# A change to a kernel

A Trainium2 kernel in Tile. Each change is traced through the code before it is run; then its result is given, and at the end why.

## The inputs

From the reference program:

~~~python
D_MODEL = 1024
BATCH = 1
SEQ = 256
DEPTH = 2
GRID_W = 64
CTX_LEN = 256
D_MIX = D_MODEL
N_HEADS_MLA = 8
QK_NOPE_DIM = 64
QK_ROPE_DIM = 32
QK_HEAD_DIM = QK_NOPE_DIM + QK_ROPE_DIM
V_HEAD_DIM = 64
Q_LORA_RANK = 384
KV_LORA_RANK = 256
D_ATTN = N_HEADS_MLA * V_HEAD_DIM
D_CONV = D_MIX // 4
CONV_WIDTH = 31
D_POOL = D_MIX // 4
POOL_WINDOWS = (2, 4, 8, 16)
POOL_GROUP_DIM = D_POOL // len(POOL_WINDOWS)
ROPE_THETA = 10000.0
Q_BLOCK = 128
OFF_Q = 0
OFF_KV = OFF_Q + Q_LORA_RANK
OFF_KR = OFF_KV + KV_LORA_RANK
OFF_CONV = OFF_KR + QK_ROPE_DIM
OFF_POOL = OFF_CONV + 2 * D_CONV
D_IN = OFF_POOL + D_POOL
N_GROUPS = 4
EXPERTS_PER_GROUP = 8
N_EXPERTS = N_GROUPS * EXPERTS_PER_GROUP
TOP_K_IN_GROUP = 2
D_EXPERT = D_MODEL // 4
LN_EPS = 1e-5
RMS_EPS = 1e-6
DEEPNORM_ALPHA = (2 * DEPTH) ** 0.25
DEEPNORM_BETA = (8 * DEPTH) ** -0.25
kernel_name = "hymba_mla_conformer_pool_hmoe_diffusion_trunk"
~~~

The reference program's inputs, by name, type and shape:

~~~text
x: float32 [1, 256, 1024]
c: float32 [1, 1024]
ctx: float32 [1, 256, 1024]
c_ctx: float32 [1024]
w_ada: float32 [2, 1024, 6144]
b_ada: float32 [2, 6144]
w_in: float32 [2, 1024, 1440]
g_q: float32 [2, 384]
w_uq: float32 [2, 384, 768]
g_kv: float32 [2, 256]
w_ukv: float32 [2, 256, 1024]
conv_w: float32 [2, 31, 256]
conv_b: float32 [2, 256]
conv_ln_g: float32 [2, 256]
conv_ln_b: float32 [2, 256]
pool_w: float32 [2, 4, 64, 64]
pool_scale: float32 [2, 256]
w_out: float32 [2, 1024, 1024]
ln1_g: float32 [2, 1024]
ln1_b: float32 [2, 1024]
w_router_group: float32 [2, 1024, 4]
b_router_group: float32 [2, 4]
w_router_expert: float32 [2, 1024, 32]
b_router_expert: float32 [2, 32]
w_gate: float32 [2, 32, 1024, 256]
w_up: float32 [2, 32, 1024, 256]
w_down: float32 [2, 32, 256, 1024]
ln2_g: float32 [2, 1024]
ln2_b: float32 [2, 1024]
~~~

## The kernel

This version passes the check below. Parts that the changes do not touch are left out, as marked.

~~~python
import math
from contextlib import ExitStack
import concourse.bass as bass
import concourse.tile as tile
from concourse import mybir
from concourse.bass import ds
from concourse._compat import with_exitstack
FT = mybir.dt.float32
FR = mybir.dt.float32r
BF = mybir.dt.bfloat16
I32 = mybir.dt.int32
AF = mybir.ActivationFunctionType
OP = mybir.AluOpType
AX = mybir.AxisListType
D = 1024
L = 2
E = 32
NG, EG = 4, 8
H = 8
DE = 256
LN_EPS, RMS_EPS = 1e-5, 1e-6
ALPHA = (2 * L) ** 0.25
QSCALE = 1.0 / math.sqrt(96.0)
CAP = 64
RING = 6
FILL = ((0, 1, 1, 1, 1, 3), (4, 0, 0, 0))
PA = (0, 1)
VP = (4, 7, 9)
@with_exitstack
def trunk(ctx: ExitStack, tc: tile.TileContext, a, out, dbg=None, cap=CAP):
    nc = tc.nc
    V, S, G, T = nc.vector, nc.scalar, nc.gpsimd, nc.tensor
    MP = bass.MemoryType.PSUM
    def dump(name, ap):
        if dbg is not None and name in dbg:
            nc.gpsimd.dma_start(dbg[name], ap)
    per = ctx.enter_context(tc.tile_pool(name="per", bufs=1))
    ring = ctx.enter_context(tc.tile_pool(name="ring", bufs=RING))
    dr = ctx.enter_context(tc.tile_pool(name="dr", bufs=1, space=bass.MemoryType.DRAM))
    plan = []
    def ada_src(l, sec):
        w = a["w_ada"][l, :, sec * D:(sec + 1) * D].rearrange("(p j) c -> p j c", j=8)
        for jp in range(4):
            plan.append((("ada", l, sec, jp), w[:, 2 * jp:2 * jp + 2, :], (2, D)))
    def in_src(l):
        w = a["w_in"][l].rearrange("(p j) c -> p j c", j=8)
        for n, c0 in (("a", 672), ("g", 928), ("p", 1184)):
            plan.append(((n, l), w[:, :, c0:c0 + 256], (8, 256)))
    def inq_src(l):
        w = a["w_in"][l].rearrange("(p j) c -> p j c", j=8)
        for h in range(2):
            plan.append((("q", l, h), w[:, 4 * h:4 * h + 4, 0:384], (4, 384)))
    def ink_src(l):
        w = a["w_in"][l].rearrange("(p j) c -> p j c", j=8)
        for h in range(2):
            plan.append((("k", l, h), w[:, 4 * h:4 * h + 4, 384:672], (4, 288)))
    def uq_src(l):
        w = a["uq"][l].rearrange("(p j) c -> p j c", j=3)
        for h in range(2):
            plan.append((("uq", l, h), w[:, :, 512 * h:512 * h + 512], (3, 512)))
    def ukv_src(l):
        plan.append((("ukv", l), a["w_ukv"][l].rearrange("(p j) c -> p j c", j=2), (2, 1024)))
    def out_src(l):
        w = a["w_out"][l].rearrange("(b p) c -> p b c", p=128)
        for hf in range(2):
            for bb in (1, 0):
                plan.append((("out", l, hf, bb), w[:, 4 * bb:4 * bb + 4, 512 * hf:512 * hf + 512], (4, 512)))
    def exp_src(l):
        for i in range(E // 2):
            for nm, src in (("wg", "w_gate"), ("wu", "w_up")):
                for s in range(2):
                    plan.append(((nm, l, 2 * i + s),
                                 a[src][l, 2 * i + s].rearrange("(p j) c -> p j c", j=8), (8, 256)))
            for s in range(2):
                plan.append((("wd", l, 2 * i + s),
                             a["w_down"][l, 2 * i + s].rearrange("(p j) c -> p j c", j=2), (2, 1024)))
# ... lines 77 to 94 left out
    issued, done_n, live = [0], [0], {}
    turn, spare = [0], []
    def pump():
        while issued[0] < len(plan) and issued[0] < done_n[0] + RING + len(spare):
# ... lines 99 to 106 left out
            else:
                t = ring.tile([128, 2048], FT, tag="ring", name="ring")
# ... lines 109 to 112 left out
    def get(key):
        assert key in live, key
        return live[key]
    def done(key):
        assert plan[done_n[0]][0] == key, (key, plan[done_n[0]][0])
        del live[key]
        done_n[0] += 1
        pump()
    cpk = per.tile([128, 17], FT, name="cpk")
# ... lines 122 to 124 left out
    x = per.tile([128, 4, D], FT, name="x")
    cst = per.tile([128, 1154], FT, name="cst")
    def first_loads():
        for t in range(4):
            nc.sync.dma_start(x[:, t, :], a["x" if t < 2 else "ctx"][0, 128 * (t % 2):128 * (t % 2) + 128, :])
# ... lines 130 to 134 left out
    def small(l):
        rw = per.tile([128, 4, 256], FT, tag="rpack", name="rpack")
        nc.scalar.dma_start(rw, a["rpack"][l])
        pk = per.tile([128, 655], FT, tag="ppack", name="ppack")
        nc.scalar.dma_start(pk, a["ppack"][l])
        P = {"gq": pk[:, 0:3], "gkv": pk[:, 3:5], "prm": pk[:, 5:75].rearrange("p (b k) -> p b k", b=2),
             "plw": pk[:, 75:331].rearrange("p (b c) -> p b c", b=2),
             "wr": pk[:, 331:619].rearrange("p (j c) -> p j c", j=8), "brb": pk[:, 619:655], "rows": rw}
        return P
    iot = per.tile([128, 512], FT, name="iot")
    G.iota(iot, pattern=[[1, 512]], base=1, channel_multiplier=0, allow_small_or_imprecise_dtypes=True)
    tokid = per.tile([128, 4], FT, name="tokid")
    G.iota(tokid, pattern=[[128, 4]], base=1, channel_multiplier=1, allow_small_or_imprecise_dtypes=True)
    ident = per.tile([128, 128], FT, name="ident")
    V.tensor_scalar(ident, iot[:, :128], tokid[:, 0:1], None, op0=OP.is_equal)
    identr = per.tile([128, 128], FR, name="identr")
    V.tensor_scalar(identr, iot[:, :128], tokid[:, 0:1], None, op0=OP.is_equal)
    upper = per.tile([128, 128], BF, name="upper")
    V.tensor_scalar(upper, iot[:, :128], tokid[:, 0:1], None, op0=OP.is_gt)
    ones = per.tile([128, 128], BF, name="ones")
    V.memset(ones, 1.0)
    scw = per.tile([128, 8, 38], FT, name="scw")
    V.memset(scw, 0.0)
    sg = per.tile([128, 2, 8], FT, name="sg")
    S.activation(sg, cv, AF.Tanh, scale=0.5)
    V.scalar_tensor_tensor(sg, sg, 1.0, cv, op0=OP.add, op1=OP.mult)
    for s in range(2):
        V.tensor_scalar(scw[:, :, 6 + s], sg[:, s, :], 0.5, None, op0=OP.mult)
    d4 = per.tile([128, 4], FT, name="d4")
    G.iota(d4, pattern=[[-1, 4]], base=4, channel_multiplier=0, allow_small_or_imprecise_dtypes=True)
    d8 = per.tile([128, 8], FT, name="d8")
    G.iota(d8, pattern=[[-1, 8]], base=8, channel_multiplier=0, allow_small_or_imprecise_dtypes=True)
    caps = per.tile([128, 7], FT, name="caps")
    G.iota(caps, pattern=[[cap, 7]], base=cap, channel_multiplier=0, allow_small_or_imprecise_dtypes=True)
    nhalf = per.tile([128, 8], FT, name="nhalf")
    V.memset(nhalf, -0.5)
    def rsqrt(dst, src, n):
        G.tensor_tensor(dst, src, nhalf[:, :n], op=OP.pow)
    def big(tag, shape, dt, name):
        return per.tile(shape, dt, tag=tag, name=name)
    def blocks(tag, n, m, dt, name):
        na = (2048 if tag[0] == "c" else 3072) // m
        out_ = []
        for part, k in (("a", min(n, na)), ("b", n - na)):
            if k > 0:
                t = big(tag + part, [128, k, m], dt, name + part)
                out_ += [t[:, i, :] for i in range(k)]
        return out_
    PLACE = {1: (0, 0), 4: (0, 1), 2: (0, 2), 5: (0, 3), 0: (1, 0), 3: (1, 1)}
# ... lines 184 to 186 left out
    def ada_mm(l, sec, ps, j0, j1):
        k = PLACE[sec][1]
        for jq in range(j0, j1):
            w = get(("ada", l, sec, jq))
            for jj in range(2):
                j = 2 * jq + jj
                for q in range(4):
                    T.matmul(ps[32 * q:32 * q + 32, :256], scw[:, j, 6 - 2 * k:38 - 2 * k],
                             w[:, jj, q * 256:q * 256 + 256], start=(j == 0), stop=(j == 7),
                             skip_group_check=True, tile_position=(0, 32 * q))
            done(("ada", l, sec, jq))
    def ada_add(l, sec, ps):
        kind = PLACE[sec][0]
        if (l, kind) not in raw:
            raw[l, kind] = per.tile([128, 256], FT, name=f"raw{l}{kind}")
            V.tensor_copy(raw[l, kind], ps[:, :256])
        else:
            V.tensor_tensor(raw[l, kind], raw[l, kind], ps[:, :256], op=OP.add)
    def ada(l, sec, psum):
        ps = psum()
        ada_mm(l, sec, ps, 0, 4)
        ada_add(l, sec, ps)
    def ada_scales(l, rows, e):
        A = per.tile([128, 256], FT, tag="Arow", name="Arow", bufs=1)
        e.tensor_tensor(A, raw[l, 0], rows[:, 0, :], op=OP.add)
        e.tensor_scalar(A, A, onecol, None, op0=OP.add)
        e.tensor_tensor(A, A, rows[:, 2, :], op=OP.mult)
        return A
    def ada_rows(l, rows):
        A = per.tile([128, 256], FT, tag="Arow", name="Arow", bufs=1)
        B = per.tile([128, 256], FT, tag="Brow", name="Brow", bufs=1)
        V.scalar_tensor_tensor(A, raw[l, 0], onecol, rows[:, 0, :], op0=OP.add, op1=OP.add)
        V.tensor_tensor(B, A, rows[:, 3, :], op=OP.mult)
        V.tensor_tensor(B, B, raw[l, 1], op=OP.add)
        V.tensor_tensor(B, B, rows[:, 1, :], op=OP.add)
        V.tensor_tensor(A, A, rows[:, 2, :], op=OP.mult)
        return A, B
    def ada_channels(A, B):
        out_ = []
        for src in (A, B):
            t = per.tile([128, 8, 32], FT, tag="chan", name="chan", bufs=2)
            V.transpose(t, src.rearrange("p (pl j) -> p j pl", j=8))
            out_.append(t)
        return out_
    def row_split(r, pool):
        hi = pool.tile([128, 256], FR, tag="rhl", name="rh", bufs=2)
        lo = pool.tile([128, 256], FR, tag="rhl", name="rl", bufs=2)
        S.activation(hi, r, AF.Copy)
        V.tensor_tensor(lo, r, hi.bitcast(FT), op=OP.subtract)
        return hi, lo
    def bcast(ps, hl, r, q0, nq):
        for q in range(nq):
            sel = identr[:, 32 * (q0 + q) + r:32 * (q0 + q) + r + 1].to_broadcast([128, 128])
            for k in range(2):
                T.matmul(ps[:, q * 256:q * 256 + 256], sel, hl[k], start=(k == 0), stop=(k == 1),
                         skip_group_check=True)
    def row_to_all(dst, src, r, q0, nq):
        v = src.rearrange("(q r) c -> r q c", r=32)[r:r + 1, q0:q0 + nq]
        nc.sync.dma_start(dst.rearrange("p (q c) -> p q c", q=nq), v.to_broadcast([128, nq, 256]))
    def stats_chain(st, mv, rstd, nmr):
        V.bn_aggr(mv, st)
        V.tensor_scalar(rstd, mv[:, 1:2], LN_EPS, None, op0=OP.add)
        rsqrt(rstd, rstd, 1)
        V.scalar_tensor_tensor(nmr, mv[:, 0:1], -1.0, rstd, op0=OP.mult, op1=OP.mult)
    def mixing(l, P, norm):
        nq = 4 if l == 0 else 2
        NQ = 128 * nq
        ns = nq // 2
        with ExitStack() as cs:
            sb = cs.enter_context(tc.tile_pool(name=f"A{l}", bufs=1, reuse_waits="tile"))
            pp = cs.enter_context(tc.tile_pool(name=f"PA{l}", bufs=8, space=MP, reuse_waits="tile"))
            def psum():
                return pp.tile([128, 512], FT, tag="p", name="p")
            def t2(dt, n=512):
                return sb.tile([128, n], dt, tag="t2", name="t2", bufs=11)
            def wtile(dt):
                return sb.tile([128, 1024], dt, tag="w", name="w", bufs=4)
            lo_n = [0]
            def wsplit(src, n, eng=None):
                hv, lv = (wtile(FR)[:, :n].rearrange("p (a b) -> p a b", a=src.shape[1]) for _ in range(2))
                h_, l_ = (v if len(src.shape) == 3 else v.rearrange("p a (b c) -> p a b c", b=src.shape[2])
                          for v in (hv, lv))
                S.activation(h_, src, AF.Copy)
                lo_n[0] += 1
                (eng or (V if lo_n[0] % 2 else G)).tensor_tensor(l_, src, h_.bitcast(FT), op=OP.subtract)
                return hv, lv
            def mm3(ps, lh, ll, rh, rl, start, stop):
                T.matmul(ps, lh, rh, start=start, stop=False, skip_group_check=True)
                T.matmul(ps, lh, rl, start=False, stop=False, skip_group_check=True)
                T.matmul(ps, ll, rh, start=False, stop=stop, skip_group_check=True)
# ... lines 277 to 291 left out
            hw = per.tile([128, 2, 33], FT, name="hw", tag="hw")
            V.tensor_scalar(hw[:, :, 0:31], prm[:, :, 0:31], 0.5, None, op0=OP.mult)
            V.tensor_scalar(hw[:, :, 31:33], prm[:, :, 32:34], 0.5, None, op0=OP.mult)
            A_, B_ = ada_rows(l, rows)
# ... lines 296 to 324 left out
            def proj_block(src, c):
                wh, wl = wsplit(src[:, :, c * 128:(c + 1) * 128], 1024)
                ps = psum()
                for j in range(8):
                    T.matmul(ps[:, :NQ], wh[:, j, :], hTh[j][:, :NQ], start=(j == 0), stop=False)
                    T.matmul(ps[:, :NQ], wh[:, j, :], hTl[j][:, :NQ], start=False, stop=False)
                    T.matmul(ps[:, :NQ], wl[:, j, :], hTh[j][:, :NQ], start=False, stop=(j == 7))
                return ps
# ... lines 333 to 352 left out
            def conv_taps(b, k0, k1):
                acc = accs[b][:, :NQ].rearrange("p (s c) -> p s c", c=256)
                for k in range(k0, k1):
                    uk = us[b][:, k:k + 542].rearrange("p (s c) -> p s c", c=271)[:, :ns, :256]
                    if k == 0:
                        V.tensor_scalar(acc, uk, hw[:, b, 0:1], prm[:, b, 31:32], op0=OP.mult, op1=OP.add)
                    else:
                        V.scalar_tensor_tensor(acc, uk, hw[:, b, k:k + 1], acc, op0=OP.mult, op1=OP.add)
            pus = [pu_[:, b, :544] for b in range(2)]
            W = 544 if l == 0 else 272
# ... lines 363 to 413 left out
            def rms_T(pss, width, nj, g, dst=None):
                nb = len(pss)
                ss = sb.tile([128, 4], FT, tag="ss", name="ss", bufs=2)
# ... lines 417 to 441 left out
            kr = sb.tile([128, 4, 32], FT, tag="kr", name="kr")
# ... lines 443 to 469 left out
            kt2 = sb.tile([128, 4, 512], FT, tag="kt2", name="kt2")
            KT = [cv1[1][:, 512 * k:512 + 512 * k] for k in range(4)] + [kt2[:, k, :] for k in range(4)]
            QT = [cv0[k][:, o + NQ * e:o + NQ * e + NQ] for k, o in ((1, 0), (0, 1024), (0, 0), (1, 1024))
# ... lines 473 to 486 left out
            def k_pair(hp):
                ps = psum()
                cols = slice(128 * hp, 128 * hp + 128)
                for j in range(2):
                    for n, (x1, x2) in enumerate(((wkh, kT[j][0]), (wkh, kT[j][1]), (wkl, kT[j][0]))):
                        T.matmul(ps, x1[:, j, cols], x2, start=(j == 0 and n == 0), stop=(j == 1 and n == 2))
                S.activation(KT[2 * hp][0:64, :], ps[0:64, :], AF.Copy)
                V.tensor_copy(KT[2 * hp + 1][64:128, :], ps[64:128, :])
# ... lines 495 to 519 left out
            cst = sb.tile([128, 4, 6], FT, tag="cst", name="cst")
            cmv = sb.tile([128, 4, 2], FT, tag="cmv", name="cmv")
            crs = sb.tile([128, 4], FT, tag="crs", name="crs")
# ... lines 523 to 552 left out
            PS, PN, PT = {}, {}, {}
            sm = sb.tile([128, 8, 3, 4], FT, tag="sm", name="sm")
# ... lines 555 to 646 left out
            def bc_row(src, r, dst=None):
                tl = dst or [t2(FT) for _ in range(2)]
                for hf in range(2):
                    row_to_all(tl[hf], src, r, 2 * hf, 2)
                return tl
            def to_dram(r, nm):
                d = dr.tile([128, 256], FT, tag=nm, name=nm)
                nc.sync.dma_start(d, r)
                return d
            wrs, brs = [], []
            def router(A_, B_):
                cA, cB = ada_channels(A_, B_)
                wb = sb.tile([128, ns, 324], FT, tag="wb", name="wb")
# ... lines 660 to 673 left out
            for h in range(H):
# ... lines 675 to 687 left out
                if h == 5:
                    A_, B_ = ada_rows(l, rows)
# ... lines 690 to 699 left out
            if ns == 2:
                dB = to_dram(B_, "dB")
                kt2 = sb.tile([128, 4, 512], FT, tag="kt2", name="kt2")
                ga = [bc_row(dA, SC2 + s, [kt2[:, 2 * s + k, :] for k in range(2)]) for s in range(ns)]
                be = [bc_row(dB, SC2 + s) for s in range(ns)]
            st = sb.tile([128, 4, 2, 6], FT, tag="st", name="st")
# ... lines 706 to 719 left out
            lg = per.tile([128, 4, 36], FT, tag="lg", name="lg")
            h2_, hT_ = (blocks(b, nq, D, FT, "hn") for b in ("b0", "b1"))
            def exact(t):
                h2 = x[:, t, :]
                if ns == 2:
                    h2 = h2_[t]
                    for hf in range(2):
                        cols = slice(hf * 512, (hf + 1) * 512)
                        V.tensor_tensor(h2[:, cols], x[:, t, cols], ga[t // 2][hf], op=OP.mult)
                        (G if t in PA else V).tensor_tensor(h2[:, cols], h2[:, cols], be[t // 2][hf], op=OP.add)
                S.activation(h2h[t], h2, AF.Copy)
                (G if t % 2 else V).tensor_tensor(h2l[t], h2, h2h[t].bitcast(FT), op=OP.subtract)
            for t in range(nq):
                mv = sb.tile([128, 4], FT, tag="mv", name="mv", bufs=4)
                stats_chain(st[:, t], mv[:, 0:2], mv[:, 2:3], mv[:, 3:4])
                S.activation(x[:, t, :], x[:, t, :], AF.Identity, bias=mv[:, 3:4], scale=mv[:, 2:3])
            todo = [(1, s_, j) for s_ in ((1, 0) if l == 0 else (5,)) for j in range(4)]
            held = {}
            def fill_ada(n):
                for _ in range(min(n, len(todo))):
                    l_, s_, j = todo.pop(0)
                    if j == 0:
                        held[s_] = psum()
                    ada_mm(l_, s_, held[s_], j, j + 1)
            fill_ada(FILL[l][0])
            for t in range(nq):
                hT = hT_[t]
                for c in range(2):
                    ps = psum()
                    for k in range(4):
                        T.transpose(ps[:, k * 128:(k + 1) * 128], x[:, t, 4 * c + k::8], ident)
                    o = hT[:, 512 * c:512 * c + 512]
                    S.activation(o, ps, AF.Copy)
                fill_ada(FILL[l][1 + t])
                ps = psum()
                for j in range(8):
                    T.matmul(ps[:, :36], hT[:, 128 * j:128 * j + 128], wrs[t // 2][:, j, :],
                             start=(j == 0), stop=False)
                T.matmul(ps[:, :36], ident[:ns, t // 2:t // 2 + 1].to_broadcast([ns, 128]), brs[0],
                         start=False, stop=True)
                V.tensor_copy(lg[:, t, :], ps[:, :36])
            fill_ada(FILL[l][-1])
            for t in range(nq):
                exact(t)
            nb = nq
            scr, so = t2(FT), [0]
            def rt(shape, nm):
                n = math.prod(shape)
                v = scr[:, so[0]:so[0] + n]
                so[0] += n
                if len(shape) == 2:
                    v = v.rearrange("p (a b) -> p a b", a=shape[0])
                elif len(shape) == 3:
                    v = v.rearrange("p (a b c) -> p a b c", a=shape[0], b=shape[1])
                return v
            def keep_(shape, nm, dt=FT):
                return per.tile([128] + shape, dt, tag=f"r_{nm}", name=nm)
            gl = lg[:, :nb, 0:4]
            el = lg[:, :nb, 4:36].rearrange("p b (g e) -> p b g e", g=4)
            r1 = rt([nb, 1], "r1")
            gs = rt([nb, 4], "gs")
            eq4 = rt([nb, 4], "eq4")
            g1h = rt([nb, 4], "g1h")
            psel = rt([nb, 1], "psel")
            V.tensor_reduce(r1[:, :, 0], gl, op=OP.max, axis=AX.X)
            V.tensor_tensor(gs, gl, r1.to_broadcast([128, nb, 4]), op=OP.subtract)
            V.scalar_tensor_tensor(eq4, gs, 0.0, d4[:, None, :].to_broadcast([128, nb, 4]), op0=OP.is_equal, op1=OP.mult)
            S.activation(gs, gs, AF.Exp)
            V.tensor_reduce(r1[:, :, 0], eq4, op=OP.max, axis=AX.X)
            V.tensor_tensor(g1h, eq4, r1.to_broadcast([128, nb, 4]), op=OP.is_equal)
            e84 = rt([nb, 8, 4], "e84")
            e8 = rt([nb, 8], "e8")
            V.tensor_tensor(e84, el.rearrange("p b g e -> p b e g"),
                            g1h[:, :, None, :].to_broadcast([128, nb, 8, 4]), op=OP.mult)
            V.tensor_reduce(e8, e84, op=OP.add, axis=AX.X)
            V.tensor_reduce(psel[:, :, 0], gs, op=OP.add, axis=AX.X)
            V.reciprocal(psel[:, :, 0], psel[:, :, 0])
            o, m = [], []
            d8b = d8[:, None, :].to_broadcast([128, nb, 8])
            for k in range(2):
                mk = rt([nb, 1], f"m{k}")
                ok = rt([nb, 8], f"o{k}")
                rk = rt([nb, 1], f"rk{k}")
                V.tensor_reduce(mk[:, :, 0], e8, op=OP.max, axis=AX.X)
                V.tensor_tensor(ok, e8, mk.to_broadcast([128, nb, 8]), op=OP.is_equal)
                V.tensor_tensor(ok, ok, d8b, op=OP.mult)
                V.tensor_reduce(rk[:, :, 0], ok, op=OP.max, axis=AX.X)
                V.tensor_tensor(ok, ok, rk.to_broadcast([128, nb, 8]), op=OP.is_equal)
                if k == 0:
                    V.scalar_tensor_tensor(e8, ok, -3.0e38, e8, op0=OP.mult, op1=OP.add)
                o.append(ok)
                m.append(mk)
            m8 = rt([nb, 8], "m8")
            V.tensor_tensor(m8, o[0], o[1], op=OP.add)
            g1b = g1h[:, :, :, None].to_broadcast([128, nb, 4, 8])
            Mf = t2(BF)[:, :nb * 32].rearrange("p (b g e) -> p b g e", b=nb, g=4)
            V.tensor_tensor(Mf, g1b, m8[:, :, None, :].to_broadcast([128, nb, 4, 8]), op=OP.mult)
            Mv = Mf.rearrange("p b g e -> p b (g e)")
            ps = psum()
            for t in range(nb):
                T.matmul(ps[:, t * 32:(t + 1) * 32], upper, Mv[:, t, :], start=True, stop=(t == 0),
                         skip_group_check=True)
                for t_ in range(t):
                    T.matmul(ps[:, t * 32:(t + 1) * 32], ones, Mv[:, t_, :], start=False, stop=(t_ == t - 1),
                             skip_group_check=True)
            for t in range(nb):
                T.matmul(ps[:, 128:160], ones, Mv[:, t, :], start=(t == 0), stop=(t == nb - 1),
                         skip_group_check=True)
            pos = keep_([nb, 32], "pos")
            V.scalar_tensor_tensor(pos, ps[:, :nb * 32].rearrange("p (b e) -> p b e", b=nb), 1.0, Mv,
                                   op0=OP.add, op1=OP.mult)
            cnt = keep_([32], "cnt")
            V.tensor_copy(cnt, ps[:, 128:160])
            dm = rt([nb, 1], "dm")
            w1 = rt([nb, 1], "w1")
            w2 = rt([nb, 1], "w2")
            V.tensor_tensor(dm, m[1], m[0], op=OP.subtract)
            S.activation(dm, dm, AF.Exp)
            V.tensor_scalar(w1, dm, 1.0, None, op0=OP.add)
            V.reciprocal(w1, w1)
            V.tensor_tensor(w1, w1, psel, op=OP.mult)
            V.tensor_tensor(w2, dm, w1, op=OP.mult)
            c8 = rt([nb, 8], "c8")
            c8b = rt([nb, 8], "c8b")
            G.tensor_tensor(c8, o[0], w1.to_broadcast([128, nb, 8]), op=OP.mult)
            G.tensor_tensor(c8b, o[1], w2.to_broadcast([128, nb, 8]), op=OP.mult)
            G.tensor_tensor(c8, c8, c8b, op=OP.add)
            G.tensor_scalar(c8, c8, 0.5, None, op0=OP.mult)
            C = keep_([nb, 4, 8], "C")
            G.tensor_tensor(C, g1b, c8[:, :, None, :].to_broadcast([128, nb, 4, 8]), op=OP.mult)
            info = keep_([nb, 16, 6], "info", FR)
            Cp = C.rearrange("p b g (i s) -> p b (g i) s", s=2)
            G.tensor_copy(info[:, :, :, 0], tokid[:, :nb, None].to_broadcast([128, nb, 16]))
            G.tensor_copy(info[:, :, :, 5], tokid[:, :nb, None].to_broadcast([128, nb, 16]))
            G.tensor_copy(info[:, :, :, 1:3], Cp)
            G.tensor_tensor(info[:, :, :, 3:5], Cp, info[:, :, :, 1:3].bitcast(FT), op=OP.subtract)
            dump(f"C{l}", C.rearrange("p b g e -> p b (g e)"))
            dump(f"pos{l}", pos)
            fill_ada(8)
            for s_ in held:
                ada_add(1, s_, held[s_])
            dump(f"lg{l}", lg[:, :nq, :])
        return h2h, h2l, (cA, cB), pos, cnt, C, info
    def moe(l, P, h2h, h2l, mod, pos, cnt, C, info):
        rows = P["rows"]
        last = l == L - 1
        nb = 4 if l == 0 else 2
        ns = nb // 2
        with ExitStack() as cs:
            sb = cs.enter_context(tc.tile_pool(name=f"M{l}", bufs=1, reuse_waits="tile"))
            pp = cs.enter_context(tc.tile_pool(name=f"PM{l}", bufs=1, space=MP, reuse_waits="tile"))
            def pbank(tag):
                return pp.tile([128, 512], FT, tag=tag, name=tag, bufs=2)
            def psm():
                return pp.tile([128, 512], FT, tag="sm", name="sm", bufs=1)
            def rt(shape, nm, dt=FT):
                return sb.tile([128] + shape, dt, tag=f"r_{nm}", name=nm)
            def bc_rows(hl, r, scale=1.0, dst=None):
                if dst is None:
                    dst = sb.tile([128, D], FT, tag="lnb", name="lnb", bufs=2)
                for hf in range(2):
                    ps = pbank("d")
                    bcast(ps, hl, r, 2 * hf, 2)
                    S.activation(dst[:, hf * 512:(hf + 1) * 512], ps, AF.Copy, scale=scale)
                return dst
            O_h, O_l = (big(b + "a", [128, 3, D], FR, "O") for b in ("b0", "b1"))
            xt_ = sb.tile([128, 8, 256], FT, tag="xt", name="xt")
            XTS = ([xt_[:, 0:4, :], xt_[:, 4:8, :]],
                   [big(b + "b", [128, 4, 256], FT, "xt") for b in ("b0", "b1")])
            GT, IW, XT, O = {}, {}, {}, {}
            def onehot(posv, n, tag="g"):
                g = sb.tile([128, nb, n, 64], FR, tag=tag, name=tag, bufs=1)
                V.tensor_tensor(g, iot[:, None, None, :64].to_broadcast([128, nb, n, 64]),
                                posv[:, :, :, None].to_broadcast([128, nb, n, 64]), op=OP.is_equal)
                return g.rearrange("p b s k -> p b (s k)")
            def slots(key, g, c0, infov):
                pi = psm()
                for t in range(nb):
                    T.matmul(pi[:, :6], g[:, t, c0:c0 + 128], infov[:, t, :], start=(t == 0), stop=(t == nb - 1))
                iw = sb.tile([128, 8], FT, tag="iw", name="iw", bufs=4)
                S.activation(iw[:, :6], pi[:, :6], AF.Copy)
                V.tensor_tensor(iw[0:64, 6:7], iw[0:64, 1:2], iw[0:64, 3:4], op=OP.add)
                V.tensor_tensor(iw[64:128, 6:7], iw[64:128, 2:3], iw[64:128, 4:5], op=OP.add)
                IW[key] = iw
                gt = sb.tile([128, nb * 128], FR, tag="gt", name="gt", bufs=5)
                V.tensor_scalar(gt, iot[:, :nb * 128], iw[:, 0:1], None, op0=OP.is_equal)
                GT[key] = gt
            def gather(key, g, n, part):
                if key != "v":
                    XT[key] = XTS[key % 2]
                ps = pbank("x")
                for jj in range(2):
                    j = 2 * part + jj
                    for t in range(nb):
                        for k, h2 in enumerate((h2h, h2l)):
                            T.matmul(ps[:, jj * 256:jj * 256 + n], h2[t][:, j::8], g[:, t, :n],
                                     start=(t == 0 and k == 0), stop=(t == nb - 1 and k == 1), skip_group_check=True)
                o_, i_ = XT[key][part // 2][:, 2 * (part % 2):2 * (part % 2) + 2, :n], ps.rearrange("p (j c) -> p j c", j=2)[:, :, :n]
                if ns == 1:
                    for jj in range(2):
                        j = 2 * part + jj
                        sc_, sh_ = (m[:, j, SC2:SC2 + 1] for m in mod)
                        if jj:
                            S.activation(o_[:, jj], i_[:, jj], AF.Identity, bias=sh_, scale=sc_)
                        else:
                            V.tensor_scalar(o_[:, jj], i_[:, jj], sc_, sh_, op0=OP.mult, op1=OP.add)
                elif part % 2:
                    S.activation(o_, i_, AF.Copy)
                else:
                    V.tensor_copy(o_, i_)
            def half(gu, xt, o0, ws, c0, halves):
                for j in range(8):
                    for s in halves:
                        T.matmul(gu[64 * s:64 * s + 64, c0:c0 + 256], xt[j // 4][:, j % 4, o0 + 64 * s:o0 + 64 * s + 64],
                                 ws[s][:, j, :], start=(j == 0), stop=(j == 7), skip_group_check=True,
                                 tile_position=(0, 64 * s))
            def hidden(gu, R, tag="hd"):
                th = sb.tile([128, 256], FT, tag="th", name="th", bufs=2)
                hd = sb.tile([128, 256], FT, tag=tag, name="hd", bufs=2 if tag == "hd" else 1)
                S.activation(th[:R], gu[:R, 0:256], AF.Tanh, scale=0.5)
                V.scalar_tensor_tensor(hd[:R], th[:R], 1.0, gu[:R, 0:256], op0=OP.add, op1=OP.mult)
                V.tensor_tensor(hd[:R], hd[:R], gu[:R, 256:512], op=OP.mult)
                return hd
            def hid_T(hd, R):
                ps = psm()
                for k in range(2):
                    T.transpose(ps[:, k * 128:k * 128 + R], hd[:R, k::2], ident[:R, :R])
                ht = sb.tile([128, 2, 128], FT, tag="ht", name="ht", bufs=2)
                S.activation(ht[:, :, :R], ps[:, :256].rearrange("p (k c) -> p k c", k=2)[:, :, :R], AF.Copy)
                return ht
            def down(key, ht, ws, halves, oh, ol, R):
                w = IW[key][:R, 6:7]
                for hf in range(2):
                    cols = slice(hf * 512, (hf + 1) * 512)
                    ps = pbank("d")
                    for k in range(2):
                        for s in halves:
                            T.matmul(ps[64 * s:64 * s + 64, :], ht[:, k, 64 * s:64 * s + 64],
                                     ws[s][:, k, cols], start=(k == 0), stop=(k == 1),
                                     skip_group_check=True, tile_position=(0, 64 * s))
                    S.activation(oh[:R, cols], ps[:R], AF.Copy, scale=w)
                    V.scalar_tensor_tensor(ol[:R, cols], ps[:R], w, oh[:R, cols].bitcast(FT),
                                           op0=OP.mult, op1=OP.subtract)
            def scatter(t, items, R, eng=(G, G)):
                n = len(items)
                for hf in range(2):
                    cols = slice(hf * 512, (hf + 1) * 512)
                    ps = pbank("y")
                    for i, key in enumerate(items):
                        for k in range(2):
                            T.matmul(ps, GT[key][:R, t * 128:(t + 1) * 128], O[key][k][:R, cols],
                                     start=(i == 0 and k == 0), stop=(i == n - 1 and k == 1))
                    tm = sb.tile([128, 512], FT, tag="tm", name="tm", bufs=4)
                    V.tensor_tensor(tm, ps, g2[t // 2][:, cols], op=OP.mult)
                    eng[hf].tensor_tensor(x[:, t, cols], x[:, t, cols], tm, op=OP.add)
            NP = E // 2
            lnb = [sb.tile([128, D], FT, tag="lnb", name="lnb", bufs=2) for _ in range(2)]
            for t_, r in zip(lnb, (LN1G, LN1B)):
                row_to_all(t_, a["rpack"][l, :, 2, :], r, 0, 4)
                G.tensor_scalar(t_, t_, ALPHA, None, op0=OP.mult)
            def residual():
                for t in range(nb):
                    e = G if t % 2 else V
                    e.tensor_tensor(x[:, t, :], x[:, t, :], lnb[0], op=OP.mult)
                    e.tensor_tensor(x[:, t, :], x[:, t, :], lnb[1], op=OP.add)
                hl = row_split(ada_scales(l, rows, G), sb)
                return [bc_rows(hl, G2 + s) for s in range(ns)]
            def hot(q):
                return onehot(pos[:, :, 4 * q:4 * q + 4], 4)
            g_ = hot(0)
            ov = sb.tile([128, 32, (128 * nb) // cap - 1], FT, tag="xv", name="ov")
            novf, novi = rt([1], "novf"), rt([1], "novi", I32)
            V.tensor_tensor(ov, cnt[:, :, None].to_broadcast(ov.shape), caps[:, None, :ov.shape[2]].to_broadcast(ov.shape),
                            op=OP.is_gt)
            V.tensor_reduce(novf, ov.rearrange("p a b -> p (a b)"), op=OP.add, axis=AX.X)
            V.tensor_copy(novi, novf)
            nov = nc.values_load(novi[0:1, 0:1], min_val=0, max_val=(256 * nb) // cap)
            rem, posr = rt([32], "rem"), rt([nb, 32], "posr")
            def left():
                V.tensor_scalar(rem, cnt, -float(cap), None, op0=OP.add)
                V.tensor_scalar(posr, pos, -float(cap), None, op0=OP.add)
            def pick():
                e1, mx1, ei, d32 = rt([32], "e1"), rt([1], "mx1"), rt([1], "ei", I32), rt([32], "d32")
                V.tensor_scalar(d32, iot[:, 0:32], -1.0, 33.0, op0=OP.mult, op1=OP.add)
                V.tensor_reduce(mx1, rem, op=OP.max, axis=AX.X)
                V.tensor_scalar(e1, rem, mx1, None, op0=OP.is_equal)
                V.tensor_tensor(e1, e1, d32, op=OP.mult)
                V.tensor_reduce(mx1, e1, op=OP.max, axis=AX.X)
                V.tensor_scalar(e1, e1, mx1, None, op0=OP.is_equal)
                V.tensor_scalar(mx1, mx1, -1.0, 32.0, op0=OP.mult, op1=OP.add)
                V.tensor_copy(ei, mx1)
                return e1, ei
            def weights(ei, wg, wu, wd):
                ev = nc.values_load(ei[0:1, 0:1], min_val=0, max_val=E - 1)
                for dst, nm, j in ((wg, "w_gate", 8), (wu, "w_up", 8), (wd, "w_down", 2)):
                    nc.gpsimd.dma_start(dst, a[nm][l, ds(ev, 1)].rearrange("o (p j) c -> p (o j) c", j=j))
            def pass_in(e1, xs):
                eb = e1[:, None, :].to_broadcast([128, nb, 32])
                t32, pv2, wv = rt([nb, 32], "t32"), rt([nb, 2], "pv2"), rt([nb, 1], "wv")
                inf = rt([nb, 6], "inf", FR)
                V.memset(pv2, 0.0)
                V.tensor_tensor(t32, posr, eb, op=OP.mult)
                V.tensor_reduce(pv2[:, :, 0], t32, op=OP.add, axis=AX.X)
                V.tensor_tensor(t32, C.rearrange("p b g e -> p b (g e)"), eb, op=OP.mult)
                V.tensor_reduce(wv[:, :, 0], t32, op=OP.add, axis=AX.X)
                for k in (0, 5):
                    V.tensor_copy(inf[:, :, k], tokid[:, :nb])
                for k in (1, 2):
                    V.tensor_copy(inf[:, :, k:k + 1], wv)
                for k in (3, 4):
                    V.tensor_tensor(inf[:, :, k:k + 1], wv, inf[:, :, 1:2].bitcast(FT), op=OP.subtract)
                V.scalar_tensor_tensor(rem, e1, -float(cap), rem, op0=OP.mult, op1=OP.add)
                V.scalar_tensor_tensor(posr, eb, -float(cap), posr, op0=OP.mult, op1=OP.add)
                go = onehot(pv2, 2, "go")
                slots("o", go, 0, inf)
                for part in range(4):
                    gather(xs, go, 64, part)
            def pass_hidden(wg, wu, xs):
                gu = pp.tile([128, 512], FT, tag="gu", name="gu", bufs=1)
                half(gu, XT[xs], 0, [wg], 0, (0,))
                half(gu, XT[xs], 0, [wu], 256, (0,))
                return hidden(gu, 64, "xv")
            def pass_out(hd, wd, oh, ol):
                ht = hid_T(hd, 64)
                down("o", ht, [wd], (0,), oh, ol, 64)
                O["o"] = (oh, ol)
                for t in range(nb):
                    scatter(t, ("o",), 64)
            def xv_rows():
                xv = sb.tile([128, 8, 64], FT, tag="xv", name="xv")
                XT["v"] = [xv[:, 0:4, :], xv[:, 4:8, :]]
            st = sb.tile([128, 4, 2, 6], FT, tag="st", name="st")
            def sum_up():
                for t in range(nb):
                    for hf in range(2):
                        V.bn_stats(st[:, t, hf, :], x[:, t, hf * 512:(hf + 1) * 512])
            def further(n0):
                with tc.If(nov > n0):
                    if n0 == 0:
                        left()
                    with tc.For_i(0, nov - n0, 1):
                        e1, ei = pick()
                        wg, wu = (big(b + "a", [128, 8, 256], FT, "wv") for b in ("b0", "b1"))
                        wd = sb.tile([128, 2, D], FT, tag="xt", name="wd")
                        weights(ei, wg, wu, wd)
                        oh, ol = (big(b + "b", [128, D], FR, "ov") for b in ("b0", "b1"))
                        xv_rows()
                        pass_in(e1, "v")
                        pass_out(pass_hidden(wg, wu, "v"), wd, oh, ol)
                    sum_up()
            if last:
                left()
                e1_, ei_ = pick()
                fw = [big(b + "b", [128, 8, 256], FT, "fw") for b in ("c0", "c1")]
                fw.append(sb.tile([128, 2, D], FT, tag="fw", name="fw"))
                for t in fw:
                    G.memset(t, 0.0)
                with tc.If(nov > 0):
                    weights(ei_, *fw)
                xv_rows()
            for part in range(4):
                gather(0, g_, 256, part)
            slots(0, g_, 0, info[:, :, 0, :])
            queue = []
            for i in range(NP):
                q, odd = divmod(i, 2)
                more = q + 1 < NP // 2
                gu = pp.tile([128, 512], FT, tag="gu", name="gu", bufs=1)
                es = (2 * i, 2 * i + 1)
                half(gu, XT[q], 128 * odd, [get(("wg", l, e)) for e in es], 0, (0, 1))
                for e in es:
                    done(("wg", l, e))
                if not odd:
                    slots(i + 1, g_, 128, info[:, :, i + 1, :])
                    if more:
                        g_ = hot(q + 1)
                for _ in range(nb // 2):
                    if queue:
                        scatter(*queue.pop(0))
                half(gu, XT[q], 128 * odd, [get(("wu", l, e)) for e in es], 256, (0, 1))
                for e in es:
                    done(("wu", l, e))
                hd = hidden(gu, 128)
                if more:
                    for part in (2 * odd, 2 * odd + 1):
                        gather(q + 1, g_, 256, part)
                    if odd:
                        slots(i + 1, g_, 0, info[:, :, i + 1, :])
                while queue:
                    scatter(*queue.pop(0))
                ht = hid_T(hd, 128)
                oh, ol = O_h[:, i % 3, :], O_l[:, i % 3, :]
                down(i, ht, [get(("wd", l, e)) for e in es], (0, 1), oh, ol, 128)
                for e in es:
                    done(("wd", l, e))
                O[i] = (oh, ol)
                if i == 0:
                    g2 = residual()
                if i % 2:
                    queue += [(t, (i - 1, i), 128) for t in range(nb)]
                if last and i == VP[0]:
                    pass_in(e1_, "v")
                if last and i == VP[1]:
                    hv = pass_hidden(fw[0], fw[1], "v")
                if last and i == VP[2]:
                    pass_out(hv, fw[2], O_h[:, (i + 1) % 3, :], O_l[:, (i + 1) % 3, :])
            while queue:
                scatter(*queue.pop(0), eng=(V, G))
            sum_up()
            if last:
                fw = sb.tile([128, 2, D], FT, tag="fw", name="fw")
                for k, r in enumerate((LN2G, LN2B)):
                    row_to_all(fw[:, k, :], a["rpack"][l, :, 2, :], r, 0, 4)
            else:
                ada(1, 2, lambda: pbank("x"))
            further(1 if last else 0)
            mv = per.tile([128, 4, 4], FT, tag="mvx", name="mvx")
            for t in range(nb):
                stats_chain(st[:, t], mv[:, t, 0:2], mv[:, t, 2:3], mv[:, t, 3:4])
            if last:
                for t in range(nb):
                    for hf in range(2):
                        cols = slice(hf * 512, (hf + 1) * 512)
                        o_t = sb.tile([128, 512], FT, tag="tm", name="o_t", bufs=4)
                        V.scalar_tensor_tensor(o_t, x[:, t, cols], mv[:, t, 0:1], fw[:, 0, cols],
                                               op0=OP.subtract, op1=OP.mult)
                        V.scalar_tensor_tensor(o_t, o_t, mv[:, t, 2:3], fw[:, 1, cols], op0=OP.mult, op1=OP.add)
                        nc.sync.dma_start(out[0, t * 128:(t + 1) * 128, cols], o_t)
        return lambda t: S.activation(x[:, t, :], x[:, t, :], AF.Identity, bias=mv[:, t, 3:4], scale=mv[:, t, 2:3])
    norm = None
    for l in range(L):
        if dbg is not None and "stop" in dbg and dbg["stop"] <= 2 * l:
            return
        P = small(l)
        r = mixing(l, P, norm)
        if dbg is not None and "stop" in dbg and dbg["stop"] <= 2 * l + 1:
            return
        norm = moe(l, P, *r)
_INS = ["x", "c", "ctx", "c_ctx", "w_ada", "b_ada", "w_in", "g_q", "w_uq", "g_kv", "w_ukv", "conv_w", "conv_b",
        "conv_ln_g", "conv_ln_b", "pool_w", "pool_scale", "w_out", "ln1_g", "ln1_b", "w_router_group",
        "b_router_group", "w_router_expert", "b_router_expert", "w_gate", "w_up", "w_down", "ln2_g", "ln2_b"]
_DIRECT = ["x", "ctx", "w_ada", "w_in", "w_ukv", "w_out", "w_gate", "w_up", "w_down"]
def _pack(v):
    import numpy as np
    f = np.float32
    o = {k: np.ascontiguousarray(v[k]) for k in _DIRECT}
    w = v["w_uq"].reshape(L, 384, 8, 96)
    rot = w[..., 64:].reshape(L, 384, 8, 2, 2, 8)
    sw = rot[..., ::-1, :].reshape(L, 384, 8, 32)
    ev = np.concatenate([w[..., :64], w[..., 64:], sw], -1)
    od = np.concatenate([w[..., 64:], sw, w[..., :64]], -1)
    o["uq"] = np.ascontiguousarray(np.where((np.arange(8) % 2 == 0)[:, None], ev, od).reshape(L, 384, 1024))
    o.update(_shape_constants())
    o["cpack"] = np.concatenate([v["c"].reshape(128, 8), v["c_ctx"].reshape(128, 8), o.pop("onecol")], 1)
    pp, rp = np.zeros((L, 128, 655), f), np.zeros((L, 128, 4, 256), f)
    for l in range(L):
        pp[l, :, 0:3] = v["g_q"][l].reshape(128, 3)
        pp[l, :, 3:5] = v["g_kv"][l].reshape(128, 2)
        cp = np.concatenate([v["conv_w"][l], v["conv_b"][l:l + 1], v["conv_ln_g"][l:l + 1],
                             v["conv_ln_b"][l:l + 1], v["pool_scale"][l:l + 1]], 0)
        pp[l, :, 5:75] = cp.T.reshape(2, 128, 35).transpose(1, 0, 2).reshape(128, 70)
        for k in range(4):
            b, h = divmod(k, 2)
            pp[l, 64 * h:64 * h + 64, 75 + 128 * b + 64 * h:75 + 128 * b + 64 * h + 64] = v["pool_w"][l, k]
        pp[l, :, 331:619] = np.concatenate([v["w_router_group"][l].reshape(128, 8, 4),
                                            v["w_router_expert"][l].reshape(128, 8, 32)], 2).reshape(128, 288)
        pp[l, :, 619:655] = np.concatenate([v["b_router_group"][l], v["b_router_expert"][l]])[None, :]
        def put(t, r, row):
            rp[l, r::32, t, :] = row.reshape(4, 256)
        ba = v["b_ada"][l].reshape(6, D)
        one = np.ones(D, f)
        for s in range(2):
            for k, sec in enumerate((1, 4, 2, 5)):
                put(0, 2 * k + s, ba[sec])
            for k, sec in enumerate((0, 3)):
                put(1, 2 * k + s, ba[sec])
            put(2, s, v["ln2_g"][l - 1] if l else one)
            put(2, 2 + s, v["ln1_g"][l])
            put(2, 4 + s, one)
            put(2, 6 + s, one)
            if l:
                put(3, s, v["ln2_b"][l - 1])
            put(3, 2 + s, v["ln1_b"][l])
        put(2, 8, v["ln1_g"][l])
        put(2, 9, v["ln1_b"][l])
        if l:
            put(2, 10, v["ln2_g"][l - 1])
            put(2, 11, v["ln2_b"][l - 1])
        put(2, 12, v["ln2_g"][l])
        put(2, 13, v["ln2_b"][l])
    o["ppack"], o["rpack"] = pp, rp
    return o
def _shape_constants():
    import numpy as np
    n, gw, dr = 256, 64, 32
    t = np.arange(n)
    inv = np.power(np.float32(10000.0), -np.arange(0, dr // 2, 2, dtype=np.float32) / np.float32(dr // 2))
    def ang(p):
        v = p.astype(np.float32)[:, None] * inv[None, :].astype(np.float32)
        return np.concatenate([v, v], -1)
    g = np.concatenate([ang(t // gw), ang(t % gw)], -1)
    sign = np.tile(np.concatenate([-np.ones(8), np.ones(8)]), 2).astype(np.float32)
    rope = np.concatenate([np.cos(g), np.sin(g) * sign], -1).astype(np.float32)
    icnt = np.zeros((128, 2, n), np.float32)
    for k, w in enumerate((2, 4, 8, 16)):
        lo, hi = np.clip(t - w // 2, 0, n - 1), np.clip(t + w // 2 - 1, 0, n - 1)
        icnt[64 * (k % 2):64 * (k % 2) + 64, k // 2, :] = (np.float32(1.0) / (hi - lo + 1).astype(np.float32))
    cst = np.zeros((128, 1154), np.float32)
    for e in range(2):
        o = 64 - 64 * e
        cst[:, 640 + 256 * e:896 + 256 * e] = 1.0
        cst[o:o + 32, 640 + 256 * e:896 + 256 * e] = rope[:, 0:32].T
        cst[o + 32:o + 64, 640 + 256 * e:896 + 256 * e] = rope[:, 32:64].T
        cst[:, 1152 + e] = 1.0
        cst[o + 32:o + 64, 1152 + e] = 0.0
    cst[:, 0:128] = rope.reshape(2, 128, 64).transpose(1, 0, 2).reshape(128, 128)
    cst[:, 128:640] = icnt.reshape(128, 512)
    onecol = np.zeros((128, 1), np.float32)
    for r in range(4):
        onecol[r::32, 0] = 1.0
    return {"cst": cst, "onecol": onecol}
def kernel(**inputs):
    import numpy as _np
    import concourse.bacc as _bacc
    from concourse import mybir as _mybir
    from concourse.bass_utils import run_bass_kernel_spmd as _run
    nc = _bacc.Bacc("TRN2", target_bir_lowering=False, num_devices=1)
    vals = _pack({k: _np.asarray(inputs[k]) for k in _INS})
    arrays, args = {}, {}
    for k, v in vals.items():
        arrays[f"in_{k}_dram"] = v
        args[k] = nc.dram_tensor(f"in_{k}_dram", v.shape, _mybir.dt.from_np(v.dtype), kind="ExternalInput").ap()
    out = nc.dram_tensor("out_0_dram", (1, 256, D), FT, kind="ExternalOutput").ap()
    with tile.TileContext(nc) as tc:
        trunk(tc, args, out)
    r = _run(nc, [arrays], core_ids=[0])
    return r.results[0]["out_0_dram"]
~~~

## The check

Each version is built for the chip and then run in the instruction-level simulator with its race detector on. The run must end, and the outputs must be finite and agree with the reference within bounds. A version can fail by a data race, a semaphore race, a deadlock, NaN or inf, wrong values, a read of memory that it has not written, or a refusal by the build. The simulator fills memory that was never written with NaN and refuses most reads of bytes that still belong to an earlier tile. Tile gives a tile its slot at its first write; tiles of one tag take their slots in the order in which the code first writes them, while other ready work may be reordered; a deadlock over slots is found when the kernel is built.

## Change 1, to the kernel above

~~~diff
--- before.py
+++ after.py
@@ -933,12 +933,11 @@
                         T.matmul(gu[64 * s:64 * s + 64, c0:c0 + 256], xt[j // 4][:, j % 4, o0 + 64 * s:o0 + 64 * s + 64],
                                  ws[s][:, j, :], start=(j == 0), stop=(j == 7), skip_group_check=True,
                                  tile_position=(0, 64 * s))
-            def hidden(gu, R, tag="hd"):
+            def gated(gu, R, tag="hd"):
                 th = sb.tile([128, 256], FT, tag="th", name="th", bufs=2)
                 hd = sb.tile([128, 256], FT, tag=tag, name="hd", bufs=2 if tag == "hd" else 1)
                 S.activation(th[:R], gu[:R, 0:256], AF.Tanh, scale=0.5)
                 V.scalar_tensor_tensor(hd[:R], th[:R], 1.0, gu[:R, 0:256], op0=OP.add, op1=OP.mult)
-                V.tensor_tensor(hd[:R], hd[:R], gu[:R, 256:512], op=OP.mult)
                 return hd
             def hid_T(hd, R):
                 ps = psm()
@@ -1038,7 +1037,9 @@
                 gu = pp.tile([128, 512], FT, tag="gu", name="gu", bufs=1)
                 half(gu, XT[xs], 0, [wg], 0, (0,))
                 half(gu, XT[xs], 0, [wu], 256, (0,))
-                return hidden(gu, 64, "xv")
+                hd = gated(gu, 64, "xv")
+                V.tensor_tensor(hd[:64], hd[:64], gu[:64, 256:512], op=OP.mult)
+                return hd
             def pass_out(hd, wd, oh, ol):
                 ht = hid_T(hd, 64)
                 down("o", ht, [wd], (0,), oh, ol, 64)
@@ -1089,6 +1090,7 @@
                 half(gu, XT[q], 128 * odd, [get(("wg", l, e)) for e in es], 0, (0, 1))
                 for e in es:
                     done(("wg", l, e))
+                hd = gated(gu, 128)
                 if not odd:
                     slots(i + 1, g_, 128, info[:, :, i + 1, :])
                     if more:
@@ -1099,7 +1101,7 @@
                 half(gu, XT[q], 128 * odd, [get(("wu", l, e)) for e in es], 256, (0, 1))
                 for e in es:
                     done(("wu", l, e))
-                hd = hidden(gu, 128)
+                V.tensor_tensor(hd, hd, gu[:, 256:512], op=OP.mult)
                 if more:
                     for part in (2 * odd, 2 * odd + 1):
                         gather(q + 1, g_, 256, part)
~~~

### Trace

1. Diff, in order.
   - Hunk 1: `hidden` becomes `gated` and loses its last multiply. It touches `th` (tag "th", bufs=2), `hd` (tag "hd" bufs=2, or "xv" bufs=1) and `gu` columns 0:256.
   - Hunk 2: `pass_hidden` calls `gated(gu, 64, "xv")` and then multiplies `hd[:64]` by `gu[:64, 256:512]`.
   - Hunk 3: the main loop calls `gated(gu, 128)` after the gate half, before `slots`, `hot`, `scatter` and the up half.
   - Hunk 4: after the up half, only `V.tensor_tensor(hd, hd, gu[:, 256:512])` remains at the old call site.

2. Names. `hidden` was called in `pass_hidden` and in the loop; both calls are replaced, and `moe` is printed whole. `gated` is defined before both uses. Is the loop's `hd` rebound between hunks 3 and 4? The code between runs `slots`, `hot`, `scatter`, `half`, `get` and `done`; none assigns the outer `hd`, and the `hd` inside `gated` and `pass_hidden` is local. The multiply uses the tile from the same trip.

3. Arithmetic, trip i=0. `half(..., 0, (0, 1))` writes `gu[0:64, 0:256]` and `gu[64:128, 0:256]` with j=0..7, `stop` at 7, so the gate sums are complete. Then th = tanh(0.5g) and hd = (th+1)·g over 128 rows. The up half fills columns 256:512 on all 128 rows, then hd·u. This is the same product in the same order as before. R=128 makes `hd` and `hd[:128]` the same extent.

4. Written bits. `gu` is 512 fp32, one 2 KiB bank. The up half's `start=(j == 0)` clears bits over the bank in the written quadrants. Could this spoil the gate data? The Trainium skill's PSUM page states that only bits are cleared, not data, and no gate matmul follows in that tile. The gate reads now even precede that clear. Columns 256:512 are not read before they are written.

5. Bank conflict. New order on `gu`: PE writes 0:256; ACT reads 0:256 (`S.activation(th[:R], gu[:R, 0:256]`); DVE reads 0:256; PE writes 256:512; DVE reads 256:512. Can the up-half matmuls run while ACT or DVE still reads the gate columns? Columns are disjoint but bank and quadrants are equal, so overlap would be a collision under the PSUM page. All accesses go through the one tile `gu`, and Tile serializes any same-bank pair of two engines within a tensor, disjoint columns included. Hence the first up matmul waits on the tanh and on the DVE op. The DVE op also waits for `th` from ACT, so those two reads do not overlap. The cost is a PE stall, not a race.

6. Do those new waits form a cycle? PE order for i=0: gate half, `slots(1, ...)` matmuls, up half. DVE: the hd write, the `slots` adds and `gt`, the `hot(1)` compare, then the multiply. The hd write needs tanh, which needs only the gate half. `hot(1)` rewrites tag "g" (bufs=1) after the readers of the old `g_`: `gather(0, ...)`, `slots(0, ...)` and `slots(1, ...)`, all earlier on PE. Nothing ahead of the up half needs the up half.

7. Middle trip, i=2 (nb=4): `queue` holds 4 scatters from i=1; two are popped between the gate and up halves. Each needs `GT`, `O` and `tm` (bufs=4), all from earlier work and independent of `hd`. Odd trip i=3 skips `slots` and `hot` here; it only has scatters if any are queued. Last trip i=15: `more` is false, and gated, up half and multiply follow the same way.

8. Slots. `hd` is now first written earlier. Tag "hd" has two slots; the write in trip i needs the tile of i-2 free, whose last reader is `hid_T` of i-2, emitted long before. Only one `hd` is live across the new interval. `th` dies at the DVE op of its own trip. Neither tag is used by the intervening calls. No tile grows.

9. The further pass. In `pass_hidden` both halves still precede `gated`, so `hd` on tag "xv" (bufs=1) takes the slot after `xv`'s last matmul. With l=1, i=7, its `gu` (bufs=1) follows the loop tile, whose last read is the multiply of hunk 4, ahead of `pass_hidden`; trip 8's `gu` follows the pass's multiply. The sequence emitted there is identical to the old one. Rows 64:128 of that `hd` stay unread because `hid_T(hd, 64)` limits itself.

10. Operands. The moved multiply has one SBUF and one PSUM input on DVE, output SBUF; one PSUM tensor input is allowed.

11. Weighing. No fault was found. The riskiest new access is the gate read beside the up-half writes in one bank; the single tile `gu = pp.tile([128, 512], FT, tag="gu", ...)` with same-bank serialization closes it. The forecast is a pass.

Verdict before the run: it passes the check (chance of passing: 96 in 100).

### Result

The version passed the check.

## Why change 1 passed

A near version deadlocked:

~~~text
DeadlockException: Deadlock detected!
Tile hd_5056 (needed by I-5058, InstTensorScalarPtr from kernel.py::940) is waiting for a slot of tag 'xv' of pool 'M0' (bufs=1); all of that tag's slots are held by xv_4943.
If the tiles on a line above must be live at the same time, raise bufs= for their tag or give some of them another tag.
  line 1255, in kernel: with tile.TileContext(nc) as tc:
~~~

From that version to this one:

~~~diff
--- before.py
+++ after.py
@@ -1037,6 +1037,6 @@
                 gu = pp.tile([128, 512], FT, tag="gu", name="gu", bufs=1)
                 half(gu, XT[xs], 0, [wg], 0, (0,))
+                half(gu, XT[xs], 0, [wu], 256, (0,))
                 hd = gated(gu, 64, "xv")
-                half(gu, XT[xs], 0, [wu], 256, (0,))
                 V.tensor_tensor(hd[:64], hd[:64], gu[:64, 256:512], op=OP.mult)
                 return hd
~~~

The easiest place to break was `pass_hidden`. Its `hd` uses tag "xv", which has one slot in `M0`, and that slot is held by the tile from `xv_rows`, reached as `XT["v"]`. Both `half` calls read that tile as their stationary operand.

The change keeps `half(gu, XT[xs], 0, [wu], 256, (0,))` above `gated(gu, 64, "xv")`. All readers of `xv` therefore come before the first write of `hd`, and the slot is free when `hd` asks for it.

The near version only exchanged these two lines. Its message names `hd_5056`, the tag 'xv' with bufs=1 and the holder `xv_4943`. The instruction type fits the `V.scalar_tensor_tensor(hd[:R], ...)` in `gated`.

The message gives no full cycle; the code supplies the likely one. `hd` waits for the release of `xv`, which needs the up half. The up half writes the `gu` bank that the `hd` instruction must read first, so it waits for that instruction.

The deciding rule, a tile released only after all its accessors, comes from Tile's slot handling; the message, which shows the slot still held by `xv_4943`, agrees with it but does not state it. In the loop, `gated(gu, 128)` may precede the up half because its default tag "hd" shares no slot with `XT[q]`.

The trace in hindsight. Step 9 decided it: "both halves still precede `gated`, so `hd` on tag "xv" (bufs=1) takes the slot after `xv`'s last matmul". That is the very order whose reversal deadlocked the near version. Step 8 covered the loop with tag "hd" and its two slots, and step 5 the shared `gu` bank. Recounted: with nb=4, two of the four queued scatters are popped between the halves at i=2, `VP[1]` is 7, and the last trip is 15. The pass settles, for the simulator, the doubts of steps 5 and 6 over the waits between the gate reads and the up half. Behaviour on a chip is not run. No step rested on left-out lines.

To carry over. When a change splits a helper and moves its first write earlier, check for each caller which tag that write takes. If the tag has one slot, every reader of the tile now holding it must be able to run before the write and must not depend on it, directly or through other work.
